# A change to a kernel

A Trainium2 kernel in raw Bass. Each change is traced through the code before it is run; then its result is given, and at the end why.

## The inputs

From the reference program:

~~~python
D_MODEL = 1024
BATCH = 1
SEQ = 1024
DEPTH = 1
MIX_WIDTH = D_MODEL
SB_HEADS = 8
SB_HEAD_DIM = 64
SB_WIDTH = SB_HEADS * SB_HEAD_DIM
SB_SCALE = SB_HEAD_DIM ** -0.5
MLA_HEADS = 4
QK_NOPE = 128
QK_ROPE = 64
V_DIM = 128
Q_LORA = 256
KV_LORA = 128
MLA_WIDTH = MLA_HEADS * V_DIM
MLA_SCALE = (QK_NOPE + QK_ROPE) ** -0.5
ROPE_BASE = 10000.0
IN_COLS = 3 * SB_WIDTH + Q_LORA + KV_LORA + QK_ROPE
D_FF = 4 * D_MODEL
BLOCK_Q = 128
NORM_EPS = 1e-6
_first_inputs = first_inputs
_narrow_inputs = first_inputs
DEPTH_2 = 2
BLOCK = 128
HEAD_DIM = 64
N_HEADS_FOX = 16
N_HEADS_DIL = 16
WIDTH_FOX = N_HEADS_FOX * HEAD_DIM
WIDTH_DIL = N_HEADS_DIL * HEAD_DIM
DIL_PATTERNS = ((128, 1), (512, 4), (2048, 16))
N_HEADS_RET = 4
RET_QK_DIM = 256
RET_V_DIM = 512
RET_CHUNK = 128
ROT_BASE = 10000.0
EPS = 1e-6
NEG = -1e30
N_EVEN = (DEPTH_2 + 1) // 2
N_ODD = DEPTH_2 // 2
EVEN_IN = 4 * WIDTH_FOX + N_HEADS_FOX + 4 * WIDTH_DIL
EVEN_MIX = WIDTH_FOX + WIDTH_DIL
f32 = jnp.float32
def setup_inputs(seed=0):
    out = dict(first_inputs(seed))
    for name, value in second_inputs(seed + 1).items():
        if name != "x":
            out[name + "_2"] = value
    return out
def setup_inputs(seed=0):
    import zlib
    import numpy as np
    out = dict(_drawn_inputs(seed))
    spreads = {}
    factors = {'even_norm_2': 8.0, 'even_b_f_2': 3.947, 'odd_norm_2': 64.0, 'final_norm_2': 7.38}
    for name, (base, spread) in spreads.items():
        noise = np.random.default_rng([zlib.crc32(name.encode()), seed]).standard_normal(out[name].shape)
        drawn = base * np.exp(spread * noise) if base else spread * noise
        out[name] = __import__('jax').numpy.asarray(drawn.astype(out[name].dtype))
    for name, factor in factors.items():
        out[name] = (out[name] * factor).astype(out[name].dtype)
    return out
~~~

## The kernel

This version passes the check below. Parts that the changes do not touch are left out, as marked.

~~~python
from contextlib import ExitStack
import numpy as np
import concourse.bass as bass
from concourse import mybir
ALU = mybir.AluOpType
ACT = mybir.ActivationFunctionType
F32 = mybir.dt.float32
FR = mybir.dt.float32r
BF16 = mybir.dt.bfloat16
I32 = mybir.dt.int32
P = 128
SEQ = 1024
D = 1024
KT = D // P
TT = SEQ // P
HALF = 512
EPS = 1e-6
NEG = -1e30
SB_HEADS, SB_DIM = 8, 64
SB_WIDTH = SB_HEADS * SB_DIM
MLA_HEADS, NOPE, ROPE, V_DIM = 4, 128, 64, 128
# ... lines 22 to 25 left out
HEADS, HEAD_DIM = 16, 64
WIDTH = HEADS * HEAD_DIM
PAIRS = HEADS // 2
DIL_BASE = 4 * WIDTH + HEADS
RET_HEADS, RET_QK, RET_V = 4, 256, 512
CHUNK = 256
CHUNKS = SEQ // CHUNK
WITHIN = 3 * P
KEY_DECAY, CHUNK_DECAY, ROW_EPS, DECAY_COLS = WITHIN, WITHIN + 2, WITHIN + 3, WITHIN + 5
# ... lines 35 to 42 left out
        self.sem = sem
        self.base = 0
    def at(self, v):
        return v + self.base
    def close(self, counts):
        self.base += counts
def shape_tables():
# ... lines 50 to 56 left out
    half = RET_QK // 2
# ... lines 58 to 60 left out
    place = r[None, :, None] + P * np.arange(CHUNK // P)[None, None, :]
# ... lines 62 to 73 left out
def program(nc, x, positions, attn_norm_g, w_in, q_a_norm_g, w_q_b, kv_a_norm_g, w_kv_b, sb_out_norm_g,
# ... lines 75 to 77 left out
    def sem(name):
        return Mark(top.enter_context(nc.semaphore(name)))
    def allocator(ctx, stage):
        def sb(name, shape, dt=F32):
            return ctx.enter_context(nc.sbuf_tensor(f"{stage}_{name}", shape, dt))
        return sb
    sb0 = allocator(top, "all")
    ps = top.enter_context(nc.psum_tensor("ps", [P, 8, HALF], F32))
    tile_in = [sem(f"tile_in{i}") for i in range(4)]
    gain_in = sem("gain_in")
    gain_turned = sem("gain_turned")
    gain_out = sem("gain_out")
    rescaled = sem("rescaled")
    table_in = sem("table_in")
    stored = sem("stored")
    squares = sem("squares")
    squares_dve = sem("squares_dve")
    mean_sq = sem("mean_sq")
    ln_done = sem("ln_done")
    root = sem("root")
    newton = sem("newton")
    normed = sem("normed")
    turned = sem("turned")
    hi_done = sem("hi_done")
    lo_done = sem("lo_done")
# ... lines 103 to 107 left out
    dense_done = sem("dense_done")
    dense_out = sem("dense_out")
    added = sem("added")
# ... lines 111 to 134 left out
    decayed = sem("decayed")
    keys_turned = sem("keys_turned")
    keys_out = sem("keys_out")
    state_ready = sem("state_ready")
    state_out = sem("state_out")
    pv_done = sem("pv_done")
    stats_done = sem("stats_done")
    relu_done = sem("relu_done")
    square_done = sem("square_done")
    h_out = [sem(f"h_out{i}") for i in range(2)]
    y_raw = [sem(f"y_raw{i}") for i in range(2)]
    step_dve = sem("step_dve")
    step_act = sem("step_act")
    step_pool = sem("step_pool")
    step_pos = sem("step_pos")
    dve_go = sem("dve_go")
    part_done = sem("part_done")
    v_moved = sem("v_moved")
    bias_ready = [sem(f"bias_ready{i}") for i in range(2)]
# ... lines 154 to 168 left out
    first_scaled = sem("first_scaled")
    H = nc.dram_tensor("scratch_h", [SEQ, D], F32).ap()
    OM = nc.dram_tensor("scratch_o", [SEQ, D], F32).ap()
# ... lines 172 to 177 left out
    ident = sb0("ident", [P, P])
# ... lines 179 to 182 left out
    R = sb0("roots_spread", [P, SEQ])
    small = sb0("small", [P, P])
    LATENTS = (Q_LORA + KV_LORA) // P
    NGAIN = 5 * KT + LATENTS
    gain_cols = small[:, 0:NGAIN]
    sums = small[:, NGAIN:NGAIN + 4 * KT].rearrange("p (a t) -> p a t", t=TT)
# ... lines 189 to 194 left out
    out2 = out.rearrange("b s d -> (b s) d")
    flat = lambda g: g.rearrange("a n -> (a n)")
    one = lambda g: g.rearrange("a k n -> (a k) n")
# ... lines 198 to 200 left out
    with nc.Block() as block:
        @block.scalar
        def _(act):
            load_exp_and_ln()
        @block.sync
        def _(sp):
            sp.sem_inc(stored.sem, 16)
        @block.vector
        def _(dve):
            for m in h_out:
                dve.sem_inc(m.sem, 16)
            dve.sem_inc(head_out.sem, 1)
            dve.sem_inc(y_out.sem, 1)
        @block.gpsimd
        def _(pool):
            nc.gpsimd.memset(ident[:], 0.0).then_inc(step_pool.sem, 1)
            nc.gpsimd.memset(mask_causal[:], 0.0).then_inc(step_pool.sem, 1)
            nc.gpsimd.memset(mask_strict[:], 0.0).then_inc(step_pool.sem, 1)
            nc.gpsimd.memset(ones[:], 1.0)
            pool.wait_ge(step_pool.sem, step_pool.at(3))
            nc.gpsimd.affine_select(out=ident[:], in_=ident[:], compare_op=ALU.not_equal, fill=1.0, base=0,
                                    pattern=[[-1, P]], channel_multiplier=1).then_inc(step_pool.sem, 1)
            nc.gpsimd.affine_select(out=mask_causal[:], in_=mask_causal[:], compare_op=ALU.is_ge, fill=NEG,
                                    base=0, pattern=[[-1, P]], channel_multiplier=1)
            nc.gpsimd.affine_select(out=mask_strict[:], in_=mask_strict[:], compare_op=ALU.is_gt, fill=NEG,
                                    base=0, pattern=[[-1, P]], channel_multiplier=1)
            pool.wait_ge(step_pool.sem, step_pool.at(4))
            nc.gpsimd.tensor_copy(ident16[:], ident[:]).then_inc(step_pool.sem, 1)
    step_pool.close(5)
    stored.close(16)
    head_out.close(1)
    y_out.close(1)
    def rstd_chain_act(act, v, ln, r):
        act.wait_ge(mean_sq.sem, mean_sq.at(1))
        nc.scalar.activation(ln, v, ACT.Ln).then_inc(ln_done.sem, 1)
        act.wait_ge(ln_done.sem, ln_done.at(1))
        nc.scalar.activation(r, ln, ACT.Exp, scale=-0.5).then_inc(root.sem, 1)
    def rstd_chain_dve(dve, v, r, q):
        dve.wait_ge(root.sem, root.at(1))
        dve.wait_ge(mean_sq.sem, mean_sq.at(1))
        nc.vector.tensor_tensor(q, r, r, ALU.mult).then_inc(newton.sem, 1)
        dve.wait_ge(newton.sem, newton.at(1))
        nc.vector.tensor_tensor(q, q, v, ALU.mult).then_inc(newton.sem, 1)
        dve.wait_ge(newton.sem, newton.at(2))
        nc.vector.tensor_scalar(q, q, -0.5, 1.5, ALU.mult, ALU.add).then_inc(newton.sem, 1)
        dve.wait_ge(newton.sem, newton.at(3))
        nc.vector.tensor_tensor(r, r, q, ALU.mult).then_inc(newton.sem, 1)
        dve.wait_ge(newton.sem, newton.at(4))
    def rstd_close():
        mean_sq.close(1)
# ... lines 251 to 402 stand in the diff
        sb = allocator(ctx, stage)
        ns = len(segments)
        W = sum(w for _, w, _ in segments)
        NK = W // P
        GROUPS = (range(0, TT // 2), range(TT // 2, TT))
        GT_ = TT // 2
        xt = resident if src is None else sb("x", [P, TT, W])
        rows_of_more = [sum(n // P for n, _ in more[:i]) for i in range(len(more) + 1)]
        NG = NK + rows_of_more[-1]
        gain_rows = sb("gain_rows", [NG, P])
        gains = gain_cols if more else sb("gains", [P, NK])
        loads = ns + len(more)
        junk = sb("junk", [P, W])
        junk_dve = sb("junk_dve", [P, W])
        stat = sb("stat", [P, 2, 5, ns, GT_])
        scaled = sb("scaled", [P, TT, ns, P]) if diagonal is None else diagonal
        def group_stat(j):
            return (stat[:, j, i] for i in range(5))
        def segment_of(k):
            return next(s for s, (c0, w, g) in enumerate(segments) if c0 <= k * P < c0 + w)
        def bank(n):
            return ps[:, n % 8, :]
        def place(n):
            g, k = divmod(n, NK)
            return (slice(None), k, slice(g * HALF, g * HALF + HALF))
        block = nc.Block()
        with block:
            @block.sync
            def _(sp):
                for c0, w, g in segments:
                    sp.dma_start(gain_rows[c0 // P:(c0 + w) // P, :], g.rearrange("(k p) -> k p", p=P))\
                        .then_inc(gain_in.sem, 16)
                for i, (n, g) in enumerate(more):
                    sp.dma_start(gain_rows[NK + rows_of_more[i]:NK + rows_of_more[i + 1], :],
                                 g.rearrange("(k p) -> k p", p=P))\
                        .then_inc(gain_in.sem, 16)
                if src is not None:
                    rows = src.rearrange("(t p) d -> p t d", p=P)
                    for i in range(4):
                        sp.dma_start(xt[:, 2 * i:2 * i + 2, :], rows[:, 2 * i:2 * i + 2, :])\
                            .then_inc(tile_in[i].sem, 16)
                if ahead is not None:
                    w, per, unit = ahead
                    for u in range(w.slots):
                        w_load(sp, w, 0, per, u, unit(0, u))
                if save is not None:
                    sp.dma_start(save.rearrange("(t p) d -> p t d", p=P), xt[:]).then_inc(stored.sem, 16)
                    sp.wait_ge(stored.sem, stored.at(16))
            @block.gpsimd
            def _(pool):
                if ahead is not None:
                    w, per, unit = ahead
                    w_open_pool(pool, w)
                    pool.wait_ge(normed.sem, normed.at(TT))
                    for u in range(w.slots):
                        w_split(pool, w, 0, per, u, fresh=True)
                if beside is not None:
                    beside(pool)
            @block.scalar
            def _(act):
                def squared(g):
                    ss, v, ln, r, q = group_stat(g)
                    for i in (0, 2):
                        t = GROUPS[g][i]
                        if src is not None:
                            act.wait_ge(tile_in[t // 2].sem, tile_in[t // 2].at(16))
                        if t:
                            act.wait_ge(squares.sem, squares.at(t // 2 * ns))
                        for s, (c0, w, _) in enumerate(segments):
                            nc.scalar.activation(junk[:, c0:c0 + w], xt[:, t, c0:c0 + w], ACT.Square,
                                                 accum_out=ss[:, s, i:i + 1]).then_inc(squares.sem, 1)
                def chain(j):
                    ss, v, ln, r, q = group_stat(j)
                    act.wait_ge(mean_sq.sem, mean_sq.at(j + 1))
# ... lines 477 to 491 left out
            def _(dve):
                def squared(g):
                    ss, v, ln, r, q = group_stat(g)
# ... lines 495 to 508 left out
                def mean(j):
                    ss, v, ln, r, q = group_stat(j)
# ... lines 511 to 513 left out
                def chain(j):
                    ss, v, ln, r, q = group_stat(j)
# ... lines 516 to 610 left out
        v, ln = roots[:, 2, :], roots[:, 3, :]
# ... lines 612 to 626 left out
        for half in range(2):
# ... lines 628 to 687 left out
        def __init__(self, sb, slots, base=None):
# ... lines 689 to 696 left out
    def w_load(sp, w, it, per, u, parts):
        sp.wait_ge(w_lo.sem, w_lo.at(it * per + u + 1))
        for dst, src in parts(w.raw[:, u % w.slots, :]):
            sp.dma_start(dst, src).then_inc(w_raw[u % w.slots].sem, 16)
    def w_open_pool(pool, w):
        pool.sem_inc(w_lo.sem, w.slots)
    def w_open_low(pool):
        pool.sem_inc(w_lo.sem, LOW_UNITS)
    def w_open_pe(pe, w, opening=True):
        pe.sem_inc(w_used.sem, w.slots - (1 if opening else 0))
# ... lines 707 to 710 left out
    def w_split(pool, w, it, per, u, loads=1, fresh=False, narrow=0):
        s = u % w.slots
        uses = per // w.slots
        pool.wait_ge(w_raw[s].sem, w_raw[s].at((it * uses + u // w.slots + 1) * 16 * loads))
        if not fresh:
            pool.wait_ge(w_used.sem, w_used.at(it * per + u + 1))
        pool.sem_inc(w_go.sem, 1)
        raw, hi, lo = w.raw[:, s, :], w.hi[:, s, :], w.lo[:, s, :]
        if u < narrow:
            raw, hi, lo = apart(raw, RET_QK), together(hi, RET_QK), together(lo, RET_QK)
        nc.gpsimd.tensor_copy(hi, raw).then_inc(w_hi.sem, 1)
        pool.wait_ge(w_hi.sem, w_hi.at(it * per + u + 1))
        nc.gpsimd.tensor_tensor(lo, raw, hi.bitcast(F32), ALU.subtract).then_inc(w_lo.sem, 1)
    def w_arrived(pe, w, it, per, u):
        pe.wait_ge(w_lo.sem, w_lo.at(it * per + u + 1 + w.slots))
    def w_close(w, rounds, per, opening=True):
# ... lines 727 to 731 left out
    def w_load_all(sp, w, rounds, per, unit, ahead, loaded=0):
# ... lines 733 to 743 left out
    def w_split_all(pool, w, rounds, per, ahead, narrow=0):
# ... lines 745 to 755 left out
    def turn_ident(dst, times):
        for _ in range(times):
            nc.tensor.transpose(dst, ident[:], ident[:])
    def product(dst, lhs, rhs, first, last, opens=False):
        (lh, ll), (rh, rl) = lhs, rhs
        ins = nc.tensor.matmul(dst, lh, rh, start=first, stop=False)
        if opens:
            ins.then_inc(w_used.sem, 1)
        nc.tensor.matmul(dst, lh, rl, start=False, stop=False)
        return nc.tensor.matmul(dst, ll, rh, start=False, stop=last)
# ... lines 766 to 768 left out
    def dense_unit(w, u, dst, half, opens=False):
# ... lines 770 to 781 left out
        rows = weight.rearrange("(k p) n -> p k n", p=P)
# ... lines 783 to 787 left out
        def unit(it, u):
            if u < n:
                return cols(up, it * HALF + u * P)
            half, pair = divmod(u - n, 2)
            return lambda raw: [(raw.rearrange("p (k c) -> p k c", c=HALF),
                                 drows[:, bass.ds(it * n + 2 * pair, 2), half * HALF:(half + 1) * HALF])]
        return unit
    def ret_unit(weight):
        rows = weight.rearrange("(k p) n -> p k n", p=P)
        qk_w, v_w = RET_HEADS * RET_QK, RET_HEADS * RET_V
        def unit(it, u):
            if u < 4:
                a, base = u % 2, qk_w * (u // 2)
                return lambda raw: [(raw.rearrange("p (k c) -> p k c", c=RET_QK),
                                     rows[:, 4 * a:4 * a + 4, bass.ds(it * RET_QK + base, RET_QK)])]
            if u < 8:
                a = u - 4
                return lambda raw: [(raw.rearrange("p (k c) -> p k c", c=RET_V),
                                     rows[:, 2 * a:2 * a + 2, bass.ds(it * RET_V + 2 * qk_w, RET_V)])]
            return cols(weight, it * RET_V + 2 * qk_w + v_w + (u - 8) * P)
# ... lines 808 to 810 left out
    def stick_stage(stage, rounds, weight, bases, w, low_units, latent_units, latent_kv, X, KR):
        ctx = ExitStack()
        sb = allocator(ctx, stage)
        per = 3
# ... lines 815 to 822 left out
        RING = 3
# ... lines 824 to 835 left out
        O = ps[:, 6, :]
# ... lines 837 to 890 left out
        block = nc.Block()
        with block:
            @block.sync
            def _(sp):
                sp.dma_start(pos, positions.rearrange("b s -> (b s)").partition_broadcast(P))\
                    .then_inc(step_pos.sem, 16)
                sp.dma_start(rf[:], tables["rope"]).then_inc(step_pos.sem, 16)
                for p in range(1, rounds):
                    for u in range(per):
                        w_load(sp, w, p, per, u, cols(weight, p * P + bases[u]))
                for v, unit in enumerate(low_units + latent_units):
                    w_load(sp, w, rounds + v // per, per, v % per, unit)
# ... lines 903 to 1270 left out
    def even_stage(stage, kinds, rounds, weight, bases, b_f, w, after, X):
        ctx = ExitStack()
        sb = allocator(ctx, stage)
        per = 4
# ... lines 1275 to 1280 left out
        NS = 16
# ... lines 1282 to 1289 left out
        RING = 4
# ... lines 1291 to 1297 left out
        stat = sb("stat", [P, 4, NS])
# ... lines 1299 to 1306 left out
        O = ps[:, 6, :]
# ... lines 1308 to 1345 left out
        block = nc.Block()
# ... lines 1347 to 1919 left out
        c0 = 3 * SB_WIDTH
# ... lines 1921 to 1948 left out
    def heads_stage(stage, C, CH, CL, rope_w, nope_w, kv_w, KR, RC, RS, QR, TR, QN, KN, QRP, KRH, KRL, V):
        ctx = ExitStack()
        sb = allocator(ctx, stage)
        SQ = sb("squares", [P, LATENTS, SEQ])
        stat = sb("stat", [P, 3, 2 * TT])
        v, ln, q = (stat[:, i, :] for i in range(3))
        r = latent_roots
        KV_ROOT = r[:, TT:2 * TT]
# ... lines 1957 to 1970 left out
        for it in range(2):
# ... lines 1972 to 1991 left out
        block = nc.Block()
# ... lines 1993 to 2144 left out
    def latent_stage(stage, QN, KN, QRP, KRH, KRL, V, rows, x, g_sb):
        ctx = ExitStack()
        sb = allocator(ctx, stage)
        PL, PS = sb("probs_long", [P, 2, SEQ]), sb("probs_short", [P, 2, HALF])
        RING = 3
        PT = sb("probsT", [P, RING, HALF])
        bias = sb("bias", [P, SEQ])
        stat = sb("stat", [P, 4, MLA_HEADS * TT])
        top_, nb, tot, inv = (stat[:, i, :] for i in range(4))
        W = SB_WIDTH
        junk, gains = R[:, 0:W], R[:, W:2 * W]
        xn = sb("xn", [P, 2, W])
        sums = sb("sums", [P, 5, TT])
        ss, v, ln, r, q = (sums[:, i, :] for i in range(5))
# ... lines 2159 to 2161 left out
        O = [ps[:, 5, :], ps[:, 6, :]]
# ... lines 2163 to 2197 left out
        block = nc.Block()
        with block:
            @block.sync
            def _(sp):
                sp.dma_start(bias[:], tables["causal"]).then_inc(table_in.sem, 16)
                sp.dma_start(gains, g_sb.partition_broadcast(P)).then_inc(gain_in.sem, 16)
                of = OM.rearrange("(t p) d -> p t d", p=P)
                for i in range(4):
                    sp.dma_start(x[:, 2 * i:2 * i + 2, :], of[:, 2 * i:2 * i + 2, 0:W]).then_inc(tile_in[i].sem, 16)
# ... lines 2207 to 2311 left out
            def _(dve):
# ... lines 2313 to 2346 left out
                def scale(t):
                    if t >= 2:
                        dve.wait_ge(turned.sem, turned.at(t - 1))
                    nc.vector.scalar_tensor_tensor(out=xn[:, t % 2, :], in0=x[:, t, :], scalar=r[:, t:t + 1],
                                                   in1=gains, op0=ALU.mult, op1=ALU.mult).then_inc(normed.sem, 1)
# ... lines 2352 to 2362 left out
                for h in range(3 * NCY):
# ... lines 2364 to 2379 left out
                    else:
                        if exists(c + 1):
                            bounded(SHORT, c + 1)
                        if c == TT - 1:
                            rstd_chain_dve(dve, v, r, q)
                            dve.wait_ge(gain_in.sem, gain_in.at(16))
# ... lines 2386 to 2407 left out
    EVEN_LEAD, RET_LEAD = (0, 1, 2, 3, 7), (0, 1, 2, 3)
# ... lines 2409 to 2413 left out
    def rows_hi(act, buffers, k):
        act.wait_ge(y_raw[k % 2].sem, y_raw[k % 2].at(16 * (k // 2 + 1)))
        nc.scalar.activation(UH[:, k, :], buffers[k % 2], ACT.Copy).then_inc(rows_hi_done.sem, 1)
# ... lines 2417 to 2430 left out
    def lead_product(pe, w, own, t, k):
        pe.wait_ge(rows_lo_done.sem, rows_lo_done.at(k + 1))
        pe.wait_ge(w_lo.sem, w_lo.at(own + 2 * w.slots + k // 2 + 1))
        at = slice(k % 2 * HALF, k % 2 * HALF + HALF)
        rows = slice(t * P, t * P + P)
        product(ps[:, t, :], (UH[:, k, rows], UL[:, k, rows]), (w.hi[:, k // 2, at], w.lo[:, k // 2, at]), k == 0, False)
    def split_following(pool, w, u, own, used, narrow=False):
        if u == 0:
            w_open_pool(pool, w)
# ... lines 2440 to 2442 left out
        pool.sem_inc(w_go.sem, 1)
        raw, hi, lo = w.raw[:, u, :], w.hi[:, u, :], w.lo[:, u, :]
        if narrow:
            raw, hi, lo = apart(raw, RET_QK), together(hi, RET_QK), together(lo, RET_QK)
        nc.gpsimd.tensor_copy(hi, raw).then_inc(w_hi.sem, 1)
# ... lines 2448 to 2457 stand in the diff
            yraw = sb("y_raw", [P, 2, SEQ])
        junk = sb("junk", [P, 2, HALF]) if squared else None
        first_gains = sb("first_gains", [P, D]) if first_gain is not None else None
        res = residual.rearrange("(t p) d -> p t d", p=P)
        def y(k):
            return (UH[:, k, :], UL[:, k, :]) if k < KT else (MH[:, k - KT, :], ML[:, k - KT, :])
        block = nc.Block()
        with block:
            @block.sync
# ... lines 2467 to 2472 stand in the diff
                    for u in range(w.slots):
                        for dst, src in following(0, u)(w.raw[:, u, :]):
                            sp.dma_start(dst, src).then_inc(w_raw[u].sem, 16)
                if save is not None:
                    rows = save.rearrange("(t p) d -> p t d", p=P)
# ... lines 2478 to 2483 stand in the diff
                if following is not None:
                    pool.wait_ge(w_lo.sem, w_lo.at(2 * per + w.slots))
# ... lines 2486 to 2495 stand in the diff
                            s = u % w.slots
                            if from_dram and k >= READY:
                                pe.wait_ge(lo_done.sem, lo_done.at(k - READY + 1))
                            rhs = (w.hi[:, s, kk * HALF:(kk + 1) * HALF], w.lo[:, s, kk * HALF:(kk + 1) * HALF])
                            ts = [t for t in range(TT) if it or k >= LEAD_K or t not in lead]
                            for t in ts:
                                if k == 0:
                                    pe.wait_ge(added.sem, added.at(TT * it + t + 1))
                                yh, yl = y(k)
                                last = product(ps[:, t, :], (yh[:, t * P:t * P + P], yl[:, t * P:t * P + P]), rhs,
# ... lines 2506 to 2513 stand in the diff
                    if k >= READY + 2:
                        act.wait_ge(lo_done.sem, lo_done.at(k - READY - 1))
                    act.dma_start(yraw[:, k % 2, :], YT[k, :, :]).then_inc(y_raw[k % 2].sem, 16)
                if before_loads is not None:
                    before_loads(act)
                if from_dram:
                    y_load(READY)
                    for k in range(READY, ktiles):
                        if k + 1 < ktiles:
                            y_load(k + 1)
                        act.wait_ge(y_raw[k % 2].sem, y_raw[k % 2].at(16 * ((k - READY) // 2 + 1)))
# ... lines 2525 to 2530 stand in the diff
                    if m >= 2:
# ... lines 2532 to 2537 stand in the diff
                if from_dram:
                    for k in range(READY, ktiles):
                        dve.wait_ge(hi_done.sem, hi_done.at(k - READY + 1))
                        nc.vector.tensor_tensor(y(k)[1], yraw[:, k % 2, :], y(k)[0].bitcast(F32), ALU.subtract)\
                            .then_inc(lo_done.sem, 1)
                if first_gain is not None:
                    dve.wait_ge(gain_in.sem, gain_in.at(16))
                    for t in range(TT):
                        dve.wait_ge(tile_in[t // 2].sem, tile_in[t // 2].at(16))
                        nc.vector.scalar_tensor_tensor(out=X[:, t, :], in0=X[:, t, :], scalar=FIRST_ROOT[:, t:t + 1],
# ... lines 2548 to 2559 stand in the diff
        for m in tile_in:
# ... lines 2561 to 2569 stand in the diff
            for i in range(2):
                y_raw[i].close(16 * ((ktiles - READY) // 2))
        ctx.close()
    def mlp_stage(stage, up, down, h, w, few, save, first_gain, following):
        ctx = ExitStack()
        sb = allocator(ctx, stage)
        GT_ = 4
        rounds = D_FF // (GT_ * P)
        per = 2 * GT_
# ... lines 2579 to 2582 left out
        RING = 4
        junk = sb("junk", [P, RING, HALF])
        first_gains = sb("first_gains", [P, D])
        unit = mlp_unit(up, down)
        total = rounds * per
        block = nc.Block()
        with block:
            @block.sync
            def _(sp):
# ... lines 2592 to 2594 left out
                sp.dma_start(first_gains[:], first_gain.partition_broadcast(P)).then_inc(gain_in.sem, 16)
# ... lines 2596 to 2600 left out
                rows = save.rearrange("(t p) d -> p t d", p=P)
                for i in range(4):
                    sp.wait_ge(added.sem, added.at(4 + 16 * (rounds - 1) + TT + 2 * i + 2))
                    sp.dma_start(rows[:, 2 * i:2 * i + 2, :], h[:, 2 * i:2 * i + 2, :]).then_inc(saved.sem, 16)
            @block.gpsimd
            def _(pool):
                pool.sem_inc(w_lo.sem, w.slots - few.slots)
# ... lines 2608 to 2613 left out
                for u in range(few.slots):
                    pool.wait_ge(w_raw[u].sem, w_raw[u].at(rounds * (per // w.slots) * 16 + 16))
                    pool.wait_ge(w_used.sem, w_used.at(total + 2))
                    pool.sem_inc(w_go.sem, 1)
                    nc.gpsimd.tensor_copy(w.hi[:, u, :], w.raw[:, u, :]).then_inc(w_hi.sem, 1)
                    pool.wait_ge(w_hi.sem, w_hi.at(total + u + 1))
                    nc.gpsimd.tensor_tensor(w.lo[:, u, :], w.raw[:, u, :], w.hi[:, u, :].bitcast(F32),
                                            ALU.subtract).then_inc(w_lo.sem, 1)
            @block.tensor
            def _(pe):
# ... lines 2624 to 2626 left out
                for it in range(rounds):
# ... lines 2628 to 2647 left out
                    for half in range(2):
                        first = GT_ + 2 * half
                        for t0 in range(0, TT, 4):
                            for k in range(GT_):
# ... lines 2652 to 2657 left out
                                for t in range(t0, t0 + 4):
# ... lines 2659 to 2661 left out
                                    opens = (t == 0 and k == 0) or (t == TT - 4 and k == 2)
# ... lines 2663 to 2669 left out
            def _(act):
# ... lines 2671 to 2679 left out
                for m in range(2 * TT):
# ... lines 2681 to 2684 left out
                    nc.scalar.activation(junk[:, m % RING, :], h[:, t, half * HALF:(half + 1) * HALF], ACT.Square,
                                         accum_out=sums[:, half, t:t + 1]).then_inc(squares.sem, 1)
# ... lines 2687 to 2744 left out
    def retention_stage(stage, weight, w, after, X):
        ctx = ExitStack()
        sb = allocator(ctx, stage)
        per = 12
# ... lines 2749 to 2752 left out
        rows = sb("rows", [P, 2, SEQ])
# ... lines 2754 to 2766 left out
        stat = sb("stat", [P, TT, 12])
        SCORES = [ps[:, 3, 0:WITHIN], ps[:, 2, 0:WITHIN]]
        block = nc.Block()
        with block:
            @block.sync
            def _(sp):
                sp.dma_start(COS[:], tables["ret_cos"]).then_inc(gain_in.sem, 16)
                sp.dma_start(SIN[:], tables["ret_sin"]).then_inc(gain_in.sem, 16)
                w_load_all(sp, w, RET_HEADS, per, ret_unit(weight), True)
                sp.wait_ge(w_lo.sem, w_lo.at(RET_HEADS * per + w.slots))
                for u in range(w.slots):
                    for dst, src in after(0, u)(w.raw[:, u, :]):
                        sp.dma_start(dst, src).then_inc(w_raw[u].sem, 16)
                sp.wait_ge(stored.sem, stored.at(16 * 2))
                rows_load(sp, ROWS)
                lead_load(sp, w, RET_HEADS * per, after)
# ... lines 2783 to 3010 left out
            def _(dve):
# ... lines 3012 to 3018 left out
                with dve.Fori(0, RET_HEADS) as it:
# ... lines 3020 to 3087 left out
                    for i in range(TT):
# ... lines 3089 to 3118 left out
                        nc.vector.tensor_scalar(YN[:, i % 2, :], o, st[:, 6:7], r, ALU.subtract, ALU.mult)\
                            .then_inc(normed.sem, 1)
# ... lines 3121 to 3148 left out
    def weights_for(stage, slots, base=None):
        ctx = ExitStack()
# ... lines 3151 to 3155 left out
    X = residual.enter_context(nc.sbuf_tensor("residual_1", [P, TT, D], F32))
# ... lines 3157 to 3159 left out
    turn_norm_stage("n1", [(0, D, flat(attn_norm_g))], src=x2, hi=UH, lo=UL, ahead=(w, 3, pair_unit(one(w_in), bases)),
               opening=False, more=((D, flat(mlp_norm_g)), (D, final_norm_g), (D, flat(even_norm)), (D, flat(odd_norm)),
# ... lines 3162 to 3175 left out
    heads_stage("heads", X[:, 0:LATENTS, :], UH[:, 0:LATENTS, :], UL[:, 0:LATENTS, :], (w.hi[:, 0, :], w.lo[:, 0, :]),
                (w.hi[:, 1, :], w.lo[:, 1, :]), latent_kv, KR, RC, RS, QR, TR[:, 0:HALF], QN, KN, QRP, KRH, KRL, V)
    latent_stage("mla", QN, KN, QRP, KRH, KRL, V, X[:, :, SB_WIDTH:], X[:, :, 0:SB_WIDTH], flat(sb_out_norm_g))
    mla.close()
    rope_rows.close()
    turn_norm_stage("no", [(0, SB_WIDTH, flat(mla_out_norm_g))], resident=X[:, :, SB_WIDTH:],
                    hi=UH[:, KT // 2:, :], lo=UL[:, KT // 2:, :], ahead=(w, KT // 2, out_unit(one(w_o))), idle=(10, 14))
    out_stage("wo", KT, one(w_o), x2, X, False, w, True, squared=True, following=mlp_unit(one(w_up), one(w_down)))
    held, w4 = weights_for("mlp", 4, w)
    mlp_stage("mlp", one(w_up), one(w_down), X, w4, w, H, final_norm_g, pair_unit(one(even_w_in), even_bases[0]))
    held.close()
    even_stage("even", ["fox", "dil"], PAIRS, one(even_w_in), even_bases, even_b_f.rearrange("a n -> n a"), w,
               out_unit(one(even_w_out)), X)
    def rows_are_stored(act):
        for m in y_stored + [stored, saved]:
            act.wait_ge(m.sem, m.at(0))
# ... lines 3192 to 3199 stand in the diff
_INS = ["x", "positions", "attn_norm_g", "w_in", "q_a_norm_g", "w_q_b", "kv_a_norm_g", "w_kv_b", "sb_out_norm_g",
        "mla_out_norm_g", "w_o", "mlp_norm_g", "w_up", "w_down", "final_norm_g", "even_norm_2", "even_w_in_2",
        "even_b_f_2", "even_w_out_2", "odd_norm_2", "odd_w_in_2", "odd_w_out_2", "final_norm_2"]
def kernel(**inputs):
    import numpy as _np
    import concourse.bacc as _bacc
# ... lines 3206 to 3213 left out
    args.append(nc.dram_tensor("out_0_dram", (1, SEQ, D), F32, kind="ExternalOutput").ap())
# ... lines 3215 to 3217 left out
~~~

## The check

Each version is built for the chip and then run in the instruction-level simulator with its race detector on. The run must end, and the outputs must be finite and agree with the reference within bounds. A version can fail by a data race, a semaphore race, a deadlock, NaN or inf, wrong values, a read of memory that it has not written, or a refusal by the build. The simulator fills memory that was never written with NaN and refuses most reads of bytes that still belong to an earlier tile.

## Change 1, to the kernel above

~~~diff
--- before.py
+++ after.py
@@ -251,152 +251,6 @@
         ln_done.close(1)
         root.close(1)
         newton.close(4)
-    def norm_stage(stage, segments, src=None, resident=None, dest=None, in_place=False, hi=None, lo=None, save=None,
-                   ahead=None, opening=True, beside=None):
-        ctx = ExitStack()
-        sb = allocator(ctx, stage)
-        ns = len(segments)
-        W = sum(w for _, w, _ in segments)
-        groups = [range(k, min(k + 4, W // P)) for k in range(0, W // P, 4)]
-        ng = len(groups)
-        xt = resident if src is None else sb("x", [P, TT, W])
-        turning = hi is not None
-        gains = sb("gains", [P, W])
-        junk = sb("junk", [P, W])
-        xn = sb("xn", [P, 2, W])
-        stat = sb("stat", [P, 5, ns, TT])
-        ss, v, ln, r, q = (stat[:, i] for i in range(5))
-        def banks(n):
-            g = groups[n % ng]
-            return ps[:, n % 4, 0:len(g) * P].rearrange("p (k c) -> p k c", c=P)
-        def place(t, g):
-            return (slice(None), slice(groups[g][0], groups[g][-1] + 1), slice(t * P, t * P + P))
-        block = nc.Block()
-        with block:
-            @block.sync
-            def _(sp):
-                for c0, w, g in segments:
-                    sp.dma_start(gains[:, c0:c0 + w], g.partition_broadcast(P)).then_inc(gain_in.sem, 16)
-                if src is not None:
-                    rows = src.rearrange("(t p) d -> p t d", p=P)
-                    for i in range(4):
-                        sp.dma_start(xt[:, 2 * i:2 * i + 2, :], rows[:, 2 * i:2 * i + 2, :])\
-                            .then_inc(tile_in[i].sem, 16)
-                if ahead is not None:
-                    w, per, unit = ahead
-                    for u in range(w.slots):
-                        w_load(sp, w, 0, per, u, unit(0, u))
-                if save is not None:
-                    sp.dma_start(save.rearrange("(t p) d -> p t d", p=P), xt[:]).then_inc(stored.sem, 16)
-                    sp.wait_ge(stored.sem, stored.at(16))
-                if dest is not None:
-                    to = dest.rearrange("(t p) d -> p t d", p=P)
-                    for t in range(TT):
-                        sp.wait_ge(normed.sem, normed.at(t + 1))
-                        sp.dma_start(to[:, t, :], xn[:, t % 2, :]).then_inc(h_out[t % 2].sem, 16)
-                    for m in h_out:
-                        sp.wait_ge(m.sem, m.at(16 * (TT // 2 + 1)))
-            @block.gpsimd
-            def _(pool):
-                if ahead is not None:
-                    w, per, unit = ahead
-                    w_open_pool(pool, w)
-                    for u in range(w.slots):
-                        w_split(pool, w, 0, per, u, fresh=True)
-                if beside is not None:
-                    beside(pool)
-            @block.scalar
-            def _(act):
-                for t in range(0, TT, 2):
-                    if src is not None:
-                        act.wait_ge(tile_in[t // 2].sem, tile_in[t // 2].at(16))
-                    if t:
-                        act.wait_ge(squares.sem, squares.at(t // 2 * ns))
-                    for s, (c0, w, g) in enumerate(segments):
-                        nc.scalar.activation(junk[:, c0:c0 + w], xt[:, t, c0:c0 + w], ACT.Square,
-                                             accum_out=ss[:, s, t:t + 1]).then_inc(squares.sem, 1)
-                rstd_chain_act(act, v, ln, r)
-                if turning:
-                    for t in range(TT):
-                        for g in range(ng):
-                            n = ng * t + g
-                            act.wait_ge(turned.sem, turned.at(n + 1))
-                            nc.scalar.activation(hi[place(t, g)], banks(n), ACT.Copy).then_inc(hi_done.sem, 1)
-            @block.vector
-            def _(dve):
-                for t in range(1, TT, 2):
-                    if src is not None:
-                        dve.wait_ge(tile_in[t // 2].sem, tile_in[t // 2].at(16))
-                    if t > 1:
-                        dve.wait_ge(squares_dve.sem, squares_dve.at(t // 2 * ns))
-                    for s, (c0, w, g) in enumerate(segments):
-                        nc.vector.tensor_tensor_reduce(out=xn[:, 0, c0:c0 + w], in0=xt[:, t, c0:c0 + w],
-                                                       in1=xt[:, t, c0:c0 + w], scale=1.0, scalar=0.0, op0=ALU.mult,
-                                                       op1=ALU.add, accum_out=ss[:, s, t:t + 1])\
-                            .then_inc(squares_dve.sem, 1)
-                dve.wait_ge(squares.sem, squares.at(TT // 2 * ns))
-                dve.wait_ge(squares_dve.sem, squares_dve.at(TT // 2 * ns))
-                for s, (c0, w, g) in enumerate(segments):
-                    last = nc.vector.tensor_scalar(v[:, s, :], ss[:, s, :], 1.0 / w, EPS, ALU.mult, ALU.add)
-                last.then_inc(mean_sq.sem, 1)
-                rstd_chain_dve(dve, v, r, q)
-                dve.wait_ge(gain_in.sem, gain_in.at(16 * ns))
-                def scale(t):
-                    if dest is not None and t >= 2:
-                        dve.wait_ge(h_out[t % 2].sem, h_out[t % 2].at(16 * (t // 2 + 1)))
-                    for s, (c0, w, g) in enumerate(segments):
-                        last = nc.vector.scalar_tensor_tensor(
-                            out=xt[:, t, c0:c0 + w] if in_place else xn[:, t % 2, c0:c0 + w], in0=xt[:, t, c0:c0 + w],
-                            scalar=r[:, s, t:t + 1], in1=gains[:, c0:c0 + w],
-                            op0=ALU.mult, op1=ALU.mult)
-                    last.then_inc(normed.sem, 1)
-                if src is not None:
-                    for i in range(4):
-                        dve.wait_ge(tile_in[i].sem, tile_in[i].at(16))
-                scale(0)
-                scale(1)
-                for t in range(TT):
-                    if turning:
-                        for g in range(ng):
-                            n = ng * t + g
-                            dve.wait_ge(hi_done.sem, hi_done.at(n + 1))
-                            nc.vector.tensor_tensor(lo[place(t, g)], banks(n), hi[place(t, g)].bitcast(F32),
-                                                    ALU.subtract).then_inc(lo_done.sem, 1)
-                    if t + 2 < TT:
-                        scale(t + 2)
-            @block.tensor
-            def _(pe):
-                if ahead is not None:
-                    w_open_pe(pe, ahead[0], opening)
-                if turning:
-                    for t in range(TT):
-                        pe.wait_ge(normed.sem, normed.at(t + 1))
-                        for g in range(ng):
-                            n = ng * t + g
-                            if n >= 4:
-                                pe.wait_ge(lo_done.sem, lo_done.at(n - 3))
-                            for c, k in enumerate(groups[g]):
-                                last = nc.tensor.transpose(ps[:, n % 4, c * P:c * P + P],
-                                                           xn[:, t % 2, k * P:k * P + P], ident[:])
-                            last.then_inc(turned.sem, 1)
-        gain_in.close(16 * ns)
-        if src is not None:
-            for m in tile_in:
-                m.close(16)
-        if save is not None:
-            stored.close(16)
-        squares.close(TT // 2 * ns)
-        squares_dve.close(TT // 2 * ns)
-        rstd_close()
-        normed.close(TT)
-        if turning:
-            turned.close(ng * TT)
-            hi_done.close(ng * TT)
-            lo_done.close(ng * TT)
-        if dest is not None:
-            for m in h_out:
-                m.close(16 * (TT // 2))
-        ctx.close()
     def turn_norm_stage(stage, segments, hi, lo, src=None, resident=None, save=None, ahead=None, opening=True,
                         beside=None, diagonal=None, more=(), idle=(0, 0)):
         ctx = ExitStack()
@@ -2448,10 +2302,15 @@
         pool.wait_ge(w_hi.sem, w_hi.at(own + u + 1))
         nc.gpsimd.tensor_tensor(lo, raw, hi.bitcast(F32), ALU.subtract).then_inc(w_lo.sem, 1)
     def out_stage(stage, ktiles, weight, residual, X, from_dram, w, ahead, before_loads=None, squared=False, save=None,
-                  first_gain=None, following=None, narrow=False, lead=()):
+                  first_gain=None, following=None, narrow=False, lead=(), final=None):
         ctx = ExitStack()
         sb = allocator(ctx, stage)
         per = ktiles // 2
+        LATE = (ktiles - 4, ktiles)
+        if final is not None:
+            last_gain, dest = final
+            gains = sb("gains", [P, D])
+            stat = sb("stat", [P, 5, TT])
         if from_dram:
             MH = sb("y_hi", [P, ktiles - KT, SEQ], FR)
             ML = sb("y_lo", [P, ktiles - KT, SEQ], FR)
@@ -2467,6 +2326,8 @@
             def _(sp):
                 if first_gain is not None:
                     sp.dma_start(first_gains[:], first_gain.partition_broadcast(P)).then_inc(gain_in.sem, 16)
+                if final is not None:
+                    sp.dma_start(gains[:], last_gain.partition_broadcast(P)).then_inc(gain_in.sem, 16)
                 w_load_all(sp, w, 2, per, out_unit(weight), ahead, 2 * w.slots if lead else 0)
                 if following is not None:
                     sp.wait_ge(w_lo.sem, w_lo.at(2 * per + w.slots))
@@ -2478,6 +2339,13 @@
                     for i in range(4):
                         sp.wait_ge(added.sem, added.at(2 * TT + 2 * i + 2))
                         sp.dma_start(rows[:, 2 * i:2 * i + 2, :], X[:, 2 * i:2 * i + 2, :]).then_inc(saved.sem, 16)
+                if final is not None:
+                    rows = dest.rearrange("(t p) d -> p t d", p=P)
+                    for t in range(TT):
+                        sp.wait_ge(rescaled.sem, rescaled.at(t + 1))
+                        sp.wait_ge(normed.sem, normed.at(t + 1))
+                        sp.dma_start(rows[:, t, :], X[:, t, :]).then_inc(h_out[0].sem, 16)
+                    sp.wait_ge(h_out[0].sem, h_out[0].at(16 * TT))
             @block.gpsimd
             def _(pool):
                 w_split_all(pool, w, 2, per, ahead)
@@ -2486,10 +2354,30 @@
                     split_following(pool, w, 0, 2 * per, 2 * per + 1, narrow)
             @block.tensor
             def _(pe):
+                def late(t, k, opens):
+                    s, kk = k // 2 % w.slots, k % 2
+                    rhs = (w.hi[:, s, kk * HALF:(kk + 1) * HALF], w.lo[:, s, kk * HALF:(kk + 1) * HALF])
+                    yh, yl = y(k)
+                    last = product(ps[:, t, :], (yh[:, t * P:t * P + P], yl[:, t * P:t * P + P]), rhs, False,
+                                   k == ktiles - 1, opens)
+                    if k == ktiles - 1:
+                        last.then_inc(dense_done.sem, 1)
+                def tile_by_tile():
+                    w_arrived(pe, w, 1, per, per - 2)
+                    for t in range(TT // 2):
+                        for k in range(LATE[0], LATE[0] + 2):
+                            late(t, k, t == 0 and k == LATE[0])
+                    w_arrived(pe, w, 1, per, per - 1)
+                    for t in range(TT // 2):
+                        for k in range(LATE[0] + 2, LATE[1]):
+                            late(t, k, t == 0 and k == LATE[0] + 2)
+                    for t in range(TT // 2, TT):
+                        for k in range(*LATE):
+                            late(t, k, False)
                 if not ahead:
                     w_open_pe(pe, w)
                 for it in range(2):
-                    for u in range(per):
+                    for u in range(per - 2 if it and final is not None else per):
                         w_arrived(pe, w, it, per, u)
                         for kk in range(2):
                             k = 2 * u + kk
@@ -2506,8 +2394,11 @@
                                                k == 0, k == ktiles - 1, kk == 0 and t == ts[0])
                                 if k == ktiles - 1:
                                     last.then_inc(dense_done.sem, 1)
-                pe.wait_ge(added.sem, added.at(2 * TT + 1))
-                turn_ident(ps[:, 0, 0:P], 9)
+                if final is not None:
+                    tile_by_tile()
+                else:
+                    pe.wait_ge(added.sem, added.at(2 * TT + 1))
+                    turn_ident(ps[:, 0, 0:P], 9)
             @block.scalar
             def _(act):
                 def y_load(k):
@@ -2525,6 +2416,17 @@
                         nc.scalar.activation(y(k)[0], yraw[:, k % 2, :], ACT.Copy).then_inc(hi_done.sem, 1)
                 for i in range(4):
                     act.dma_start(X[:, 2 * i:2 * i + 2, :], res[:, 2 * i:2 * i + 2, :]).then_inc(tile_in[i].sem, 16)
+                def near_root(t):
+                    v, ln, r = (stat[:, i, t:t + 1] for i in range(1, 4))
+                    act.wait_ge(mean_sq.sem, mean_sq.at(t + 2))
+                    nc.scalar.activation(ln, v, ACT.Ln).then_inc(ln_done.sem, 1)
+                    act.wait_ge(ln_done.sem, ln_done.at(t + 1))
+                    nc.scalar.activation(r, ln, ACT.Exp, scale=-0.5).then_inc(root.sem, 1)
+                def scale_first_half(t):
+                    act.wait_ge(newton.sem, newton.at(3 * t + 3))
+                    act.wait_ge(first_scaled.sem, first_scaled.at(t + 1))
+                    nc.scalar.activation(X[:, t, 0:HALF], X[:, t, 0:HALF], ACT.Copy, scale=stat[:, 3, t:t + 1])\
+                        .then_inc(rescaled.sem, 1)
                 for m in range(2 * TT if squared else 0):
                     half, t = divmod(m, TT)
                     act.wait_ge(added.sem, added.at(TT + m + 1))
@@ -2532,6 +2434,12 @@
                         act.wait_ge(squares.sem, squares.at(m - 1))
                     nc.scalar.activation(junk[:, m % 2, :], X[:, t, half * HALF:(half + 1) * HALF], ACT.Square,
                                          accum_out=sums[:, half, t:t + 1]).then_inc(squares.sem, 1)
+                    if final is not None and half:
+                        if t:
+                            scale_first_half(t - 1)
+                        near_root(t)
+                if final is not None:
+                    scale_first_half(TT - 1)
             @block.vector
             def _(dve):
                 dve.sem_inc(added.sem, TT)
@@ -2548,12 +2456,46 @@
                                                        in1=first_gains[:], op0=ALU.mult, op1=ALU.mult)\
                             .then_inc(first_scaled.sem, 1)
                     dve.wait_ge(first_scaled.sem, first_scaled.at(TT))
-                with dve.Fori(0, 2) as it:
+                def mean_of(t):
+                    base, v = stat[:, 0, t:t + 1], stat[:, 1, t:t + 1]
+                    dve.wait_ge(squares.sem, squares.at(TT + t + 1))
+                    nc.vector.tensor_scalar(v, sums[:, 1, t:t + 1], 1.0 / D, base, ALU.mult, ALU.add)\
+                        .then_inc(mean_sq.sem, 1)
+                def scale_second_half(t):
+                    v, r, q = stat[:, 1, t:t + 1], stat[:, 3, t:t + 1], stat[:, 4, t:t + 1]
+                    dve.wait_ge(root.sem, root.at(t + 1))
+                    nc.vector.tensor_scalar(q, v, r, r, ALU.mult, ALU.mult).then_inc(newton.sem, 1)
+                    dve.wait_ge(newton.sem, newton.at(3 * t + 1))
+                    nc.vector.tensor_scalar(q, q, -0.5, 1.5, ALU.mult, ALU.add).then_inc(newton.sem, 1)
+                    dve.wait_ge(newton.sem, newton.at(3 * t + 2))
+                    nc.vector.tensor_scalar(r, q, r, None, ALU.mult).then_inc(newton.sem, 1)
+                    dve.wait_ge(newton.sem, newton.at(3 * t + 3))
+                    nc.vector.scalar_tensor_tensor(out=X[:, t, HALF:D], in0=X[:, t, HALF:D], scalar=r,
+                                                   in1=gains[:, HALF:D], op0=ALU.mult, op1=ALU.mult)\
+                        .then_inc(normed.sem, 1)
+                with dve.Fori(0, 1 if final is not None else 2) as it:
                     for t in range(TT):
                         dve.wait_ge(dense_done.sem, dense_done.at(TT * it + t + 1))
                         dve.wait_ge(tile_in[t // 2].sem, tile_in[t // 2].at(16))
                         x_at = X[:, t, bass.ds(it * HALF, HALF)]
                         nc.vector.tensor_tensor(x_at, ps[:, t, :], x_at, ALU.add).then_inc(added.sem, 1)
+                if final is not None:
+                    dve.wait_ge(gain_in.sem, gain_in.at(16))
+                    for t in range(TT):
+                        dve.wait_ge(squares.sem, squares.at(t + 1))
+                        nc.vector.tensor_tensor(X[:, t, 0:HALF], X[:, t, 0:HALF], gains[:, 0:HALF], ALU.mult)\
+                            .then_inc(first_scaled.sem, 1)
+                    nc.vector.tensor_scalar(stat[:, 0, :], sums[:, 0, :], 1.0 / D, EPS, ALU.mult, ALU.add)\
+                        .then_inc(mean_sq.sem, 1)
+                    dve.wait_ge(mean_sq.sem, mean_sq.at(1))
+                    for t in range(TT):
+                        dve.wait_ge(dense_done.sem, dense_done.at(TT + t + 1))
+                        nc.vector.tensor_tensor(X[:, t, HALF:D], ps[:, t, :], X[:, t, HALF:D], ALU.add)\
+                            .then_inc(added.sem, 1)
+                        if t:
+                            scale_second_half(t - 1)
+                        mean_of(t)
+                    scale_second_half(TT - 1)
         w_close(w, 2, per)
         dense_done.close(2 * TT)
         added.close(3 * TT)
@@ -2561,9 +2503,15 @@
             m.close(16)
         if squared:
             squares.close(2 * TT)
-        if first_gain is not None:
+        if first_gain is not None or final is not None:
             gain_in.close(16)
             first_scaled.close(TT)
+        if final is not None:
+            mean_sq.close(TT + 1)
+            newton.close(3 * TT)
+            for m in (ln_done, root, rescaled, normed):
+                m.close(TT)
+            h_out[0].close(16 * TT)
         if from_dram:
             hi_done.close(ktiles - READY)
             lo_done.close(ktiles - READY)
@@ -3192,8 +3140,8 @@
     out_stage("we", 2 * PAIRS, one(even_w_out), H, X, True, w, True, rows_are_stored, squared=True, save=H,
               first_gain=final_norm_g, following=ret_unit(one(odd_w_in)), narrow=True)
     retention_stage("ret", one(odd_w_in), w, out_unit(one(odd_w_out)), X)
-    out_stage("wr", 2 * PAIRS, one(odd_w_out), H, X, True, w, True, rows_are_stored, lead=RET_LEAD)
-    norm_stage("nz", [(0, D, final_norm_2)], resident=X, dest=out2)
+    out_stage("wr", 2 * PAIRS, one(odd_w_out), H, X, True, w, True, rows_are_stored, squared=True, lead=RET_LEAD,
+              final=(final_norm_2, out2))
     residual.close()
     kept.close()
     top.close()
~~~

### Trace

1. The hunks in order:
 - `norm_stage` is deleted. It used `h_out[0]` and `h_out[1]`, `xn`, and banks 0 to 3.
 - `out_stage` gains `final`, `LATE`, `gains` [P,1024] and `stat` [P,5,8].
 - SP loads `gains` on `gain_in`. At the end it stores eight X tiles on `h_out[0]` and waits `at(16 * TT)`.
 - PE gets `late` and `tile_by_tile`; the second round's ordinary loop stops at `per - 2`.
 - ACT gets `near_root` and `scale_first_half`, touching `ln_done`, `root` and `rescaled`.
 - DVE gets `mean_of` and `scale_second_half`, a one-trip Fori, then an unrolled second half.
 - The closes are extended, and "wr" is called with `squared=True` and `final`.

2. PE units. For "wr", ktiles=16, per=8 and LATE=(12,16). Round 1 runs u=0..5, so k=0..11. `w_arrived(pe, w, 1, per, per - 2)` then covers k=12,13, and the next wait covers k=14,15. Each late group has one `opens` (t=0, k=12 and k=14), so opens number 8+6+2=16, as before. Tiles 4 to 7 read both last units after unit 7 has opened; could a later split overwrite the first of them? "wr" passes no `following`, and `w_load_all` covers two rounds only. For w with two slots (the `w.hi[:, 0]` and `w.hi[:, 1]` uses fit this), opening unit 6 releases slot 1 of unit 5. The Trainium skill says matmuls complete in program order, so unit 5 is finished by then. This closes.

3. Y rows. `late` has no `lo_done` wait. Round 0 ran every u and waited `lo_done` for every k from READY to 15 on the same engine. No later writer of `y(k)` is printed. This closes.

4. PSUM. Tile t uses bank t. Its round 1 k=0 product waits `added.at(TT * it + t + 1)`, which is 9+t, met by the 8 opening increments plus adds 0..t of the first half. Late products use start False in the bank's own group, so one `first_mm` clears each bank. `dense_done` rises in order t=0..3, then 4..7. DVE reads bank t after `dense_done.at(8 + t + 1)`, and PE never returns to that bank. No collision is possible.

5. First half on DVE. The Fori runs it=0, adding to columns 0:512, with `added` going from 8 to 16. ACT m=t waits `added.at(8 + t + 1)`, squares, and raises `squares`. DVE waits `squares.at(t + 1)` before the in-place gain multiply. That orders ACT's read and, through ACT's own wait, DVE's earlier add. `gains` is waited by `gain_in.at(16)`. `stat[:, 0]` follows all eight squares, and `mean_sq.at(1)` orders its use as a pointer scalar.

6. Second half, t=0. DVE adds, bringing `added` to 17. ACT m=8 waits at(17), squares, and `near_root(0)` waits `mean_sq.at(2)`. DVE's `mean_of(0)` waits `squares.at(9)` and gives mean_sq 2. ACT then gives ln_done 1 and root 1.
 At t=1, DVE adds (18) and `scale_second_half(0)` waits root 1, with newton 1, 2, 3. ACT squares m=9, `scale_first_half(0)` waits `newton.at(3)` and `first_scaled.at(1)`, then `near_root(1)` waits mean_sq 3 from `mean_of(1)`.
 At t=7, newton reaches 21 for tile 6 and mean_sq reaches 9. The tail gives root 8, newton 24, normed 8 and rescaled 8. Is there a cycle? DVE's `scale_second_half(t-1)` needs only root t, raised before ACT's wait for newton 3(t-1)+3. No cycle. The closes TT+1, 3*TT and TT agree.

7. Overwrite of X's second half. DVE's scaling of tile t-1 follows `mean_of(t-1)`, which waited `squares.at(TT + t)`, so the ACT square is complete. `r` is read after the root wait, and each in-place q or r step has its newton wait. SP waits both `rescaled` and `normed` before storing a tile, so both halves are complete.

8. Operands and space. The pointer scalars are fp32 [P,1] columns. The skill's ScalarE page allows a pointer scale on an activation. DVE's add has one PSUM input. Buffers new to "wr" are junk 4096 B, gains 4096 B and stat 160 B. "we" already carries junk and `first_gains`, 8192 B, so growth beyond that stage's pair is 160 B; the full sum cannot be formed.

9. `h_out[0]` count. The opening block runs `for m in h_out: dve.sem_inc(m.sem, 16)`. The closes printed after it cover `step_pool`, `stored`, `head_out` and `y_out`, not `h_out`. Could a left-out line have closed the 16? The deleted code decides this: for t=2 it waited `h_out[0].at(32)` after one store of 16, and at the end `m.at(16 * (TT // 2 + 1))`, 80, after four stores worth 64. That passing code can end only if the semaphore stands 16 above its base on entry. The diff leaves the opening increment in place.

10. New waits on it. Eight stores take the value from base+16 to base+144. `sp.wait_ge(h_out[0].sem, h_out[0].at(16 * TT))` asks for 128. After seven whole stores the value is 16+112=128, so the wait can pass with 16 increments outstanding. Are the eight stores ordered so that the missing ones are known? SP issues each after `rescaled` and `normed` but never waits for an earlier store. The skill's DMA page says completion is not FIFO per issuing engine, and that with DMAs sharing a semaphore an intermediate value does not tell which bytes landed. Any 112 of 128 engine increments can meet this wait. The old code waited for the whole total.

11. Effect. The last wait of the kernel can be met by differing sets of DMA increments, and an output tile may still be in flight. Both addresses of each store are otherwise ordered, nothing rewrites X or `out` afterwards, and the arithmetic is finite. The fault is therefore in the semaphore, with no competing memory access. It exists whatever the schedule of the compute engines, because the constant is short by the opening 16. The compute handshakes and bank use close, so the forecast is a semaphore race reported at SP's final `h_out[0]` wait.

Verdict before the run: it fails with a semaphore race (chance of passing: 13 in 100).

### Result

The version failed with a semaphore race.

~~~text
SemaphoreRace: SP (I-30004) waits for semaphore $165 h_out0 >= 128, which can be met by SP (I-28819) (incremented it to 32), SP (I-28822) (incremented it to 48), SP (I-28825) (incremented it to 64), SP (I-28828) (incremented it to 80), SP (I-28831) (incremented it to 96), SP (I-28834) (incremented it to 112), SP (I-28837) (incremented it to 128) and also by SP (I-28822) (incremented it to 48), SP (I-28825) (incremented it to 64), SP (I-28828) (incremented it to 80), SP (I-28831) (incremented it to 96), SP (I-28834) (incremented it to 112), SP (I-28837) (incremented it to 128), SP (I-28840) (incremented it to 144): on hardware the wait may pass after either.
~~~

## Trying a fix

Steps 9 and 10 found this fault. The message confirms it: `h_out0` starts 16 above its base, so seven stores (32 to 128) or the stores from 48 to 144 meet the wait for 128. The wait must count 144; the opening increment may have left-out users.

~~~diff
--- before.py
+++ after.py
@@ -2346,5 +2346,5 @@
                         sp.wait_ge(normed.sem, normed.at(t + 1))
                         sp.dma_start(rows[:, t, :], X[:, t, :]).then_inc(h_out[0].sem, 16)
-                    sp.wait_ge(h_out[0].sem, h_out[0].at(16 * TT))
+                    sp.wait_ge(h_out[0].sem, h_out[0].at(16 * (TT + 1)))
             @block.gpsimd
             def _(pool):
~~~

The opening 16 and eight stores of 16 make exactly 144, so the patched wait passes only after every store has landed and no other increments can meet it. A deadlock would need a smaller opening count, which the message's first store value of 32 rules out. The close adds only the stores' 128, which keeps the standing 16. A hidden second fault in the new handshakes is the remaining risk, and a small one, since the trace closes them. Chance of passing: 93 in 100.

The patched version passed the check.

The run confirms that a wait for 144 ends and leaves no race; the patched version was not run on a chip. The patch cures the fault: no set of seven stores reaches 144. It gives up no overlap and no part of the change. Deleting the opening `dve.sem_inc(m.sem, 16)` and keeping the total of 128 is another place to mend, if no left-out line needs it.

## Why change 1 failed

Where a wait counts DMA increments, as here, an increment that it did not count is safe only when it is ordered after the wait, or after the increments that the wait counted. The store left out is ordered after neither. The ground is the one that step 10 names: completion is not FIFO per issuing engine.

Before the change, the deleted `norm_stage` was protected by its `m.at(16 * (TT // 2 + 1))`, a whole total.

On a chip the wait can really pass with one store's worth of increments missing. Whether an output row is then lost depends on what follows the kernel's end, which no printed line settles.

The trace in hindsight. The forecast was right, and by the real cause. Steps 9 and 10 decided it, and they hold: the opening increment is printed, and the deleted waits show that no left-out line had closed its 16.

Step 2's two slots were inferred from `w.hi[:, 0, :]` and `w.hi[:, 1, :]`, and step 8's space total could not be formed. The patched version passes with the same late products, scaling handshakes and buffers, so the check finds no fault in them. Step 11's point that an output tile may still be in flight was not run on a chip.

To carry over. When a change reuses a semaphore for a new stream of DMAs, look for an opening increment that still stands above its base, and check that the final wait, counted from the base, equals that increment plus every DMA's 16.
